# A change to a kernel

A Trainium2 kernel in raw Bass. Each change is traced through the code before it is run; then its result is given, and at the end why.

## The inputs

From the reference program:

~~~python
D_MODEL = 1024
BATCH = 1
SEQ = 1024
DEPTH = 1
CHUNK = 64
N_MIXERS = 3
N_HEADS = 16
HEAD_DIM = D_MODEL // N_HEADS
Q_BLOCK = 128
SG_CHUNK = 128
SG_WIDTH = D_MODEL
SG_GROUPS = 8
SG_GROUP_DIM = SG_WIDTH // SG_GROUPS
CONV_WIDTH = 31
D_FF = 4 * D_MODEL
N_A = (DEPTH + 2) // N_MIXERS
N_B = (DEPTH + 1) // N_MIXERS
N_C = DEPTH // N_MIXERS
EPS = 1e-6
D_MIX = D_MODEL
D_POOL = D_MIX // 4
POOL_WINDOWS = (2, 4, 8, 16)
N_POOL_GROUPS = len(POOL_WINDOWS)
POOL_GROUP = D_POOL // N_POOL_GROUPS
D_RWKV = D_MIX - D_POOL
HEAD_SIZE = 64
N_RWKV_HEADS = D_RWKV // HEAD_SIZE
D_DECAY_LORA = 64
D_AAA_LORA = 64
D_GATE_LORA = 128
D_RWKV_IN = 3 * D_RWKV + D_DECAY_LORA + D_AAA_LORA + D_GATE_LORA
D_IN = D_POOL + D_RWKV_IN
N_GROUPS = 4
EXPERTS_PER_GROUP = 8
N_EXPERTS = N_GROUPS * EXPERTS_PER_GROUP
TOP_K = 2
D_EXPERT = D_MODEL // 4
ROW_BLOCK = 128
LN_EPS = 1e-5
LNX_EPS = 64e-5
DEEPNORM_ALPHA = (2.0 * DEPTH) ** 0.25
DEEPNORM_BETA = (8.0 * DEPTH) ** -0.25
def setup_inputs(seed=0):
    out = dict(first_inputs(seed))
    for name, value in second_inputs(seed + 1).items():
        if name != "x":
            out[name + "_2"] = value
    return out
def setup_inputs(seed=0):
    import zlib
    import numpy as np
    out = dict(_drawn_inputs(seed))
    spreads = {}
    factors = {'norm_mix': 4.219,
     'fox_q_norm': 5.695,
     'fox_k_norm': 6.257,
     'a0_2': 4.622,
     'k_k_2': 23.644,
     'k_a_2': 3.193,
     'lnx_b_2': 28.92,
     'ln1_b_2': 3.768,
     'router_group_b_2': 4.998,
     'router_expert_b_2': 7.635,
     'ln2_b_2': 5.52,
     'w_up_2': 4.148,
     'lnx_g_2': 3.401}
    for name, (base, spread) in spreads.items():
        noise = np.random.default_rng([zlib.crc32(name.encode()), seed]).standard_normal(out[name].shape)
        drawn = base * np.exp(spread * noise) if base else spread * noise
        out[name] = __import__('jax').numpy.asarray(drawn.astype(out[name].dtype))
    for name, factor in factors.items():
        out[name] = (out[name] * factor).astype(out[name].dtype)
    return out
~~~

## The kernel

This version passes the check below. Parts that the changes do not touch are left out, as marked.

~~~python
from contextlib import ExitStack
import concourse.bass as bass
from concourse import mybir
F32 = mybir.dt.float32
BF16 = mybir.dt.bfloat16
I32 = mybir.dt.int32
U32 = mybir.dt.uint32
ALU = mybir.AluOpType
ACT = mybir.ActivationFunctionType
AX = mybir.AxisListType
P = 128
S = 1024
D = 1024
TT = S // P
KT = D // P
NB = 512
HEADS = 16
HD = D // HEADS
QKV = 3 * D
D_FF = 4 * D
FT = D_FF // P
EPS = 1e-6
class Scope:
    def __init__(self, nc, tag):
        self.nc, self.tag, self.stack = nc, tag, ExitStack()
    def __enter__(self):
        self.stack.__enter__()
        return self
    def __exit__(self, *a):
        return self.stack.__exit__(*a)
    def sb(self, name, shape, dt=F32):
        return self.stack.enter_context(self.nc.sbuf_tensor(f"{self.tag}_{name}", shape, dt))
    def ps(self, name, shape, dt=F32):
        return self.stack.enter_context(self.nc.psum_tensor(f"{self.tag}_{name}", shape, dt))
    def sem(self, name):
        handle = self.stack.enter_context(self.nc.semaphore(f"{self.tag}_{name}"))
        USED.append(handle)
        return handle
# ... lines 39 to 44 left out
        def _(pool):
            at = 0
            while at < len(numbers):
                end = at
                while end + 1 < len(numbers) and numbers[end + 1] == numbers[end] + 1:
                    end += 1
                pool.sem_clear(range(numbers[at], numbers[end] + 1))
                at = end + 1
def constants(nc, scope):
    ident = scope.sb("ident", [P, P])
    ones = scope.sb("ones", [P, P])
# ... lines 56 to 62 left out
        def _(pool):
            nc.gpsimd.memset(ident[:], 0.0).then_inc(cleared, 1)
            nc.gpsimd.memset(ones[:], 1.0).then_inc(cleared, 1)
            nc.gpsimd.memset(cumul[:], 1.0).then_inc(cleared, 1)
            nc.gpsimd.memset(ident16[:], 0.0).then_inc(cleared, 1)
            nc.gpsimd.memset(future16[:], 0.0).then_inc(cleared, 1)
            pool.wait_ge(cleared, 5)
            for m in (ident, ident16):
                nc.gpsimd.affine_select(out=m[:], in_=m[:], compare_op=ALU.not_equal, fill=1.0, base=0,
                                        pattern=[[-1, P]], channel_multiplier=1).then_inc(built, 1)
            nc.gpsimd.affine_select(out=cumul[:], in_=cumul[:], compare_op=ALU.is_ge, fill=0.0, base=0,
                                    pattern=[[1, P]], channel_multiplier=-1).then_inc(built, 1)
            nc.gpsimd.affine_select(out=future16[:], in_=future16[:], compare_op=ALU.is_ge, fill=-1e30, base=0,
                                    pattern=[[-1, P]], channel_multiplier=1).then_inc(built, 1)
            pool.wait_ge(built, 4)
    return ident, ones, cumul, ident16, future16
def column_sums(nc, acc, pmod, ones):
    for m in range(2 * KT):
# ... lines 81 to 86 stand in the diff
    nc.vector.tensor_tensor(modc[:, n, 0, :], pmod[:, KT:2 * KT], cols[:, bias + KT:bias + 2 * KT], ALU.add).then_inc(finished, 1)
    dve.wait_ge(finished, 2)
# ... lines 89 to 213 stand in the diff
    HPB = HN // HD
    PRODUCTS = ("m1", "m2", "m5", "m6", "m7", "m4", "m3")
    LAST_PAIR = ("m5", "m6", "m4", "m1", "m2", "m7", "m3")
    PARTS = ("c11", "u2", "u3", "u4", "c22", "c21", "c12")
    READS = {"m1": (), "m2": ("c11",), "m6": ("u2",), "m7": ("u3",), "m5": ("u4", "c22"), "m4": ("c21",), "m3": ("c12",)}
# ... lines 219 to 233 stand in the diff
        tokens, columns = s.sem("tokens"), s.sem("columns")
        prep, root, set_up, staged = (s.sem(n) for n in "prep root set_up staged".split())
        def order(i):
            return LAST_PAIR if i == 3 else PRODUCTS
        steps = [(c, i, name) for c in range(CHUNKS) for i in range(4) for name in order(i)]
        mm_at = {key: n + 1 for n, key in enumerate(steps)}
        bank_of = {key: n % 8 for n, key in enumerate(steps)}
        def part_at(c, i, name):
# ... lines 242 to 252 stand in the diff
                sp.dma_start(f_rows, fe).then_inc(f_out, 16)
                sp.wait_ge(f_out, 16)
                for c in range(2, CHUNKS):
                    sp.wait_ge(mm, 28 * (c - 1))
                    sp.dma_start(wq[:, c % 2, :, :], w_qkv[c]).then_inc(w_in[c % 2], 16)
            @block.tensor
            def _(pe):
                def product(c, i, name):
                    at = mm_at[c, i, name] - 1
                    if at >= 8:
# ... lines 263 to 265 left out
                        else:
                            pe.wait_ge(part, max(part_at(before[0], before[1], r) for r in READS[before[2]]))
# ... lines 268 to 276 stand in the diff
                               "m3": lambda k: S4[k][:, i * P:(i + 1) * P]}[name]
                    moving = {"m1": lambda k: B[:, k, 0:HN], "m2": lambda k: B[:, HK + k, 0:HN], "m5": lambda k: T1[:, k, :],
                              "m6": lambda k: T2[:, k, :], "m7": lambda k: B[:, k, HN:QN], "m4": lambda k: T4[:, k, :],
                              "m3": lambda k: B[:, HK + k, HN:QN]}[name]
                    for k in range(HK):
# ... lines 282 to 297 stand in the diff
            @block.scalar
            def _(act):
                def squares(c, i, name):
# ... lines 301 to 303 left out
                    act.wait_ge(part, part_at(c, i, name))
                    t2, n2 = BLOCKS_OF[name]
                    at = c * QN + n2 * HN
                    nc.scalar.activation(sq, main[:, i + 4 * t2, at:at + HN], ACT.Square).then_inc(squared, 1)
                def first(c, i):
                    act.wait_ge(mm, mm_at[c, i, "m1"])
                    if c or i:
# ... lines 311 to 316 stand in the diff
                        if c < NORMED:
                            for name in SQUARES:
                                squares(c, i, name)
                        if c == 0 and i == 0:
                            act.wait_ge(f_lin, 3)
                            nc.scalar.activation(fe, fe, ACT.Exp).then_inc(f_act, 1)
                            act.wait_ge(f_act, 1)
                            nc.scalar.activation(fe, fe, ACT.Ln, bias=1.0).then_inc(f_act, 1)
                        if c == NORMED and i == 0:
                            act.wait_ge(prep, 1)
                            nc.scalar.activation(norm, norm, ACT.Sqrt).then_inc(root, 1)
            @block.vector
            def _(dve):
                tt = nc.vector.tensor_tensor
                def token_sums():
                    A11, A12, A21, A22 = ([hT[:, k0 + k, t0:t0 + NB] for k in range(HK)]
                                          for t0, k0 in ((0, 0), (0, HK), (NB, 0), (NB, HK)))
                    return A11, A12, A21, A22
                def sum_rows(S, a, b, op):
                    for k in range(HK):
                        last = tt(S[k], a[k], b[k], op)
                    last.then_inc(tokens, 1)
                def column_sum(c, n):
                    B = wq[:, c % 2]
# ... lines 341 to 350 stand in the diff
                    t2, n2 = BLOCKS_OF[name]
                    at = c * QN + n2 * HN
                    return main[:, i + 4 * t2, at:at + HN]
                def add(c, i, name, out, product, other):
                    dve.wait_ge(mm, mm_at[c, i, product])
                    tt(out, ps[:, bank_of[c, i, product], 0:HN], other, ALU.add).then_inc(part, 1)
# ... lines 357 to 399 left out
                def mean_squares():
                    dve.wait_ge(summed, 16 * NORMED)
                    nc.vector.tensor_scalar(norm, ss[:, :, 0:2 * HEADS], 1.0 / HD, EPS, ALU.mult, ALU.add).then_inc(prep, 1)
                    nc.vector.memset(gain[:, 3:4], HD ** -0.5).then_inc(set_up, 1)
                    dve.wait_ge(gain_in, 32)
                    dve.wait_ge(set_up, 1)
                    nc.vector.scalar_tensor_tensor(out=gain[:, 2:3], in0=gain[:, 0:1], scalar=gain[:, 1:2], in1=gain[:, 3:4],
                                                   op0=ALU.mult, op1=ALU.mult).then_inc(set_up, 1)
# ... lines 408 to 423 stand in the diff
                    if c == 2:
                        dve.wait_ge(f_out, 16)
# ... lines 426 to 433 left out
                    if c + 1 == NORMED:
                        mean_squares()
# ... lines 436 to 441 stand in the diff
                    nc.gpsimd.tensor_tensor(q, q, norm[:, :, w * HEADS:w * HEADS + 2].unsqueeze(3).to_broadcast([P, TT, 2, HD]),
                                            ALU.mult).then_inc(staged, 1)
                pool.wait_ge(staged, 2)
# ... lines 445 to 476 left out
def stage_attention(nc, x, xres, qkv, norm, gain, tail, f_rows, w_ada, w_o, silu, ada_acc, ident, ident16, future16):
    first = attention_turns()
    with Scope(nc, "att") as s:
# ... lines 480 to 489 left out
        turn = s.ps("turn", [P, 2, NB])
# ... lines 491 to 495 left out
        turned = [s.sem("turned0"), s.sem("turned1")]
# ... lines 497 to 751 left out
QB = NB // 2
def finish_pass(nc, dve, C, gate, xres, t1, ended, base, copied):
    m1, m5, m6, m7, m2, m4, m3 = (C[:, i, :] for i in range(7))
# ... lines 755 to 759 left out
    def row(c, t, n, from_step):
        cs = slice(n * NB, (n + 1) * NB)
        dve.wait_ge(ended, from_step)
        scaled = step(nc.vector.tensor_tensor(c, c, gate[:, cs], ALU.mult))
# ... lines 764 to 793 left out
def stage_out_mlp(nc, main, tail, early, w1, w2, w_head, xres, ada_acc, b_ada, cols, modc, gates, ones, ident):
    HK = KT // 2
# ... lines 796 to 799 left out
    with Scope(nc, "mlp") as s:
# ... lines 801 to 803 left out
        ss = s.sb("ss", [P, TT, 2])
        st = s.sb("st", [P, 3, TT])
        ps = s.ps("ps", [P, 8, NB])
        w1s = early.rearrange("p (n k c) -> p n k c", n=2, k=KT)
        hT = main[:, :, 2 * D:3 * D]
        xn = w2s[:, 2:4, :, :].rearrange("p a f d -> p (a f) d")
# ... lines 810 to 813 left out
        sums = [w2s[:, n, :, :].rearrange("p a (b c) -> p (a b) c", c=NB) for n in range(2)]
        u2, u3, u4, c22 = (small[:, n, :] for n in range(4))
        T1, T2, T4 = (tail[:, n * D:(n + 1) * D].rearrange("p (k c) -> p k c", k=HK) for n in range(3))
# ... lines 817 to 822 left out
        brow_in, mm_mod, mm_gate, finished, gate_row = (s.sem(n) for n in "brow_in mm_mod mm_gate finished gate_row".split())
        mm, gated, added = s.sem("mm"), s.sem("gated"), s.sem("added")
        sq_done, var_ok, root, rstd_ok, xn_done, turned, h_taken = (
            s.sem(n) for n in "sq_done var_ok root rstd_ok xn_done turned h_taken".split())
# ... lines 827 to 829 left out
        up, down, taken, part, squared = s.sem("up"), s.sem("down"), s.sem("taken"), s.sem("part"), s.sem("squared")
        summed, tokens, made, whole, copied, ended = (
            s.sem(n) for n in "summed tokens made whole copied ended".split())
# ... lines 833 to 840 left out
        def bank(n, name):
            extra = 0 if n < 2 else min(2 * (n - 1), 8)
            return (7 * n + PRODUCTS.index(name) + extra) % 8
# ... lines 844 to 870 left out
        with nc.Block() as block:
# ... lines 872 to 912 left out
            def _(pe):
# ... lines 914 to 989 left out
                def down_product(g, j, name):
# ... lines 991 to 995 left out
                    T, S = down_sum[j % 2][0:3], down_sum[j % 2][3]
# ... lines 997 to 1221 left out
                def variance(half):
                    hs = slice(4 * half, 4 * half + 4)
                    dve.wait_ge(sq_done, 8 * half + 8)
                    nc.vector.tensor_tensor(st[:, 0, hs], ss[:, hs, 0], ss[:, hs, 1], ALU.add).then_inc(var_ok, 1)
                    dve.wait_ge(var_ok, 2 * half + 1)
                    nc.vector.tensor_scalar(st[:, 0, hs], st[:, 0, hs], 1.0 / D, EPS, ALU.mult, ALU.add).then_inc(var_ok, 1)
                def inverse_root(half):
                    hs = slice(4 * half, 4 * half + 4)
                    dve.wait_ge(root, half + 1)
                    nc.vector.reciprocal(st[:, 2, hs], st[:, 1, hs]).then_inc(rstd_ok, 1)
# ... lines 1232 to 1293 left out
        self.sem, self.names = sem, names.split()
# ... lines 1295 to 1314 left out
        ps = s.ps("ps", [P, 8, NB])
# ... lines 1316 to 1319 left out
        acc = main[:, 6:8, 0:PAD + S]
# ... lines 1321 to 1323 left out
        mm, copied, cleared, ended = s.sem("mm"), s.sem("copied"), s.sem("cleared"), s.sem("ended")
# ... lines 1325 to 1348 left out
            def _(pool):
                nc.gpsimd.memset(blank[:], 0.0).then_inc(blank_ready, 1)
# ... lines 1351 to 1471 left out
        half = s.sb("half", [P, 4])
# ... lines 1473 to 1511 left out
        w_in = [s.sem("w_in_r"), s.sem("w_in_k"), s.sem("w_in_v")]
# ... lines 1513 to 1544 left out
        def each_unit(eng, body, around_last=None):
# ... lines 1546 to 1555 left out
            def _(sp):
                for n in range(2):
                    sp.dma_start(main[:, :, D + n * NB:D + (n + 1) * NB], w_mix[n]).then_inc(mix_in, 16)
                for p in range(1, PAIRS):
                    for n in (1, 0, 2):
                        sp.wait_ge(pe_a.sem, pe_a.at((p - 1) * WPAIRS + WPAIRS - 1, "rkv"[n]))
                        sp.dma_start(ws[:, n, :, :], w_rkv[p][:, n, :, :]).then_inc(w_in[n], 16)
                        if n == 0:
                            sp.wait_ge(pe_a.sem, pe_a.at((p - 1) * WPAIRS + WPAIRS - 1, "g"))
                            sp.dma_start(up[:], lora_up[p]).then_inc(up_in, 16)
                sp.wait_ge(mix_in, 32)
                sp.wait_ge(pe_a.sem, pe_a.at(UNITS - 1, "g"))
                for n in range(2):
                    sp.dma_start(lora_in[:, n, :], ln_rows[n].partition_broadcast(P)).then_inc(rows_in, 16)
                sp.wait_ge(rows_in, 32)
# ... lines 1571 to 1820 left out
                    def copy(steps, dst, src):
                        nc.scalar.copy(dst, src).then_inc(steps.sem, 1)
                    def bank(b):
                        return ps[:, b, 0:UT]
# ... lines 1825 to 2094 left out
        hT = s.sb("hT", [P, 2, KT, P])
# ... lines 2096 to 2107 left out
        both = s.sb("both", [P, TT, EXPERTS])
        sums = s.sb("sums", [P, TT + 1, EXPERTS])
# ... lines 2110 to 2125 left out
        mm, mm_taken, v, root_ready, rooted, h_ready, h_out = (s.sem(n) for n in
                                                               "mm mm_taken vector_step root_ready rooted h_ready h_out".split())
        turned, taken, logit, lg_taken, both_ready, counted, pos_taken, total = (
            s.sem(n) for n in "turned taken logit lg_taken both_ready counted pos_taken total".split())
# ... lines 2130 to 2132 left out
            def _(sp):
                sp.dma_start(wr[:], w_router).then_inc(c_in, 16)
                sp.dma_start(br[:], b_router.partition_broadcast(P)).then_inc(c_in, 16)
                sp.dma_start(cnt[:], counts_in.partition_broadcast(P)).then_inc(c_in, 16)
                for n in range(AHEAD):
                    sp.dma_start(gu[n], w_gu[n]).then_inc(g_in, 16)
                    sp.dma_start(dn[n], w_d[n]).then_inc(g_in, 16)
                for t in range(TT):
                    sp.wait_ge(h_ready, t + 1)
                    sp.dma_start(h_dram[t * P:(t + 1) * P, :], hres[:, t, :]).then_inc(h_out, 16)
                sp.wait_ge(h_out, 16 * TT)
                sp.wait_ge(g_in, 32 * AHEAD)
# ... lines 2145 to 2151 left out
                def turn(t):
                    pe.wait_ge(h_ready, t + 1)
                    if t:
                        pe.wait_ge(taken, 2 * t)
                    for k in range(KT):
                        last = nc.tensor.transpose(ps[:, 4 + k // 4, (k % 4) * P:(k % 4 + 1) * P],
                                                   hres[:, t, k * P:(k + 1) * P], ident[:])
                    last.then_inc(turned, 1)
# ... lines 2160 to 2221 left out
            def _(pool):
                nc.gpsimd.iota(toki[:], pattern=[[P, TT]], base=0, channel_multiplier=1).then_inc(tok_ready, 1)
# ... lines 2224 to 2331 left out
def stage_experts_combine(nc, h_dram, w_gu, w_d, gu, dn, xg, over, tok_of_row, y_dram, room, rows, diag, hres, dest, wgt, ln_rows, out_rows,
                          ident):
    NW = 4
    RING = 4
    with Scope(nc, "ex") as s:
# ... lines 2337 to 2340 left out
        hT = s.sb("hT", [P, 2, 2, P])
# ... lines 2342 to 2345 left out
        ps = s.ps("ps", [P, 2 * RING, NB])
        px, pg, ph, py = (ps[:, 2 * n:2 * n + 2, :] for n in range(4))
# ... lines 2348 to 2354 left out
        w_in = [s.sem(f"w_in{n}") for n in range(NW)]
        x_in = [s.sem(f"x_in{n}") for n in range(NW)]
# ... lines 2357 to 2365 left out
        with nc.Block() as block:
# ... lines 2367 to 2592 left out
            def _(dve):
# ... lines 2594 to 2657 left out
                for t in range(TT):
                    dve.wait_ge(summed, t + 1)
                    nc.vector.tensor_tensor_reduce(out=hres[:, t, :], in0=ps[:, 2 * (t % RING):2 * (t % RING) + 2, :].rearrange("p a b -> p (a b)"),
                                                   in1=hres[:, t, :], scale=1.0, scalar=0.0, op0=ALU.add, op1=ALU.add,
                                                   accum_out=mv[:, t, 0:1]).then_inc(added, 1)
# ... lines 2663 to 2673 left out
def first_program(nc, A, scope, xres, f_rows, consts):
    ident, ones, cumul, ident16, future16 = consts
    main = scope.sb("main", [P, TT, QKV])
    gates = scope.sb("gates", [P, 2, D])
    modc = scope.sb("modc", [P, 2, 2, KT])
    cols = scope.sb("cols", [P, 9 * KT])
    silu = scope.sb("silu", [P, KT])
    norm = scope.sb("norm", [P, TT, 2 * HEADS])
    gain = scope.sb("gain", [P, 4])
# ... lines 2683 to 2691 stand in the diff
    early = scope.sb("early", [P, 8 * NB])
    stage_out_mlp(nc, main, tail, early[:], A["w1"], A["w2"], A["w_head"], xres, ada_acc, A["b_ada"], cols, modc, gates, ones, ident)
    return main, tail, early[:], gates, norm[:]
def second_program(nc, A, scope, main, tail, early, gates, norm, xres, h_dram, y_dram, out_rows, consts):
    ident, ones, cumul = consts[:3]
# ... lines 2697 to 2700 left out
            ps = x.ps("ps", [P, 8, NB])
# ... lines 2702 to 2719 left out
def layouts_second(np, I):
    wi = I["w_in_2"][0]
# ... lines 2722 to 2770 left out
def layouts_first(np, I):
    wi = I["fox_w_in"][0]
    return {
        "x": I["x"][0],
        "cols1": np.concatenate([col(I["c"][0]), col(I["b_ada"][0]), col(I["norm_mix"][0]), col(I["norm_mlp"][0])], axis=1),
# ... lines 2776 to 2782 stand in the diff
        "w1": chunks(I["w_mlp_in"][0], 2 * P),
        "w2": I["w_mlp_out"][0].reshape(FT, P, D),
    }
def kernel(**inputs):
# ... lines 2787 to 2789 left out
    I = {k: np.asarray(v) for k, v in inputs.items()}
    L = {**layouts_first(np, I), **layouts_second(np, I), **layouts_third(np, I)}
    nc = _bacc.Bacc("TRN2", target_bir_lowering=False, num_devices=1)
    arrays, A = {}, {}
    for name, a in L.items():
        a = np.ascontiguousarray(a)
        arrays[f"in_{name}"] = a
        A[name] = nc.dram_tensor(f"in_{name}", a.shape, mybir.dt.from_np(a.dtype), kind="ExternalInput").ap()
    out = nc.dram_tensor("out_0", (1, S, D), F32, kind="ExternalOutput").ap()
    h_rows = nc.dram_tensor("h_rows", (S, D), F32, kind="Internal").ap()
    f_rows = nc.dram_tensor("f_rows", (HEADS, S), F32, kind="Internal").ap()
    y_rows = nc.dram_tensor("y_rows", (ROWS, D), F32, kind="Internal").ap()
    USED.clear()
    with Scope(nc, "all") as g:
        consts = constants(nc, g)
        xres = g.sb("xres", [P, TT, D])
        main, tail, early, gates, norm = first_program(nc, A, g, xres, f_rows, consts)
# ... lines 2807 to 2810 left out
~~~

## The check

Each version is built for the chip and then run in the instruction-level simulator with its race detector on. The run must end, and the outputs must be finite and agree with the reference within bounds. A version can fail by a data race, a semaphore race, a deadlock, NaN or inf, wrong values, a read of memory that it has not written, or a refusal by the build. The simulator fills memory that was never written with NaN and refuses most reads of bytes that still belong to an earlier tile.

## Change 1, to the kernel above

~~~diff
--- before.py
+++ after.py
@@ -81,6 +81,20 @@
         last = nc.tensor.matmul(pmod[:, m:m + 1], lhsT=acc[m // KT][:, (m % KT) * P:(m % KT + 1) * P],
                                 rhs=ones[:, 0:1], start=True, stop=True)
     return last
+def turned_rows(bank):
+    by_piece = bank.rearrange("p (j g r) -> p r g j", j=4, g=4)
+    return by_piece[:, 0, 0:2, :], by_piece[:, 0, 2:4, :]
+def first_columns_of_modulation(nc, dve, bank, cols, modc, finished):
+    shift, scale = turned_rows(bank)
+    bias, norm = KT, 7 * KT
+    def two_rows(columns):
+        return columns.rearrange("p (g j) -> p g j", g=2)
+    nc.vector.tensor_tensor(two_rows(modc[:, 0, 1, :]), shift, two_rows(cols[:, bias:bias + KT]), ALU.add).then_inc(finished, 1)
+    nc.vector.tensor_tensor(two_rows(modc[:, 0, 0, :]), scale, two_rows(cols[:, bias + KT:bias + 2 * KT]), ALU.add).then_inc(finished, 1)
+    dve.wait_ge(finished, 2)
+    nc.vector.scalar_tensor_tensor(out=modc[:, 0, 0, :], in0=modc[:, 0, 0, :], scalar=1.0, in1=cols[:, norm:norm + KT],
+                                   op0=ALU.add, op1=ALU.mult).then_inc(finished, 1)
+    dve.wait_ge(finished, 3)
 def modulation_columns(nc, dve, pmod, cols, n, modc, finished):
     bias, norm = KT + 3 * n * KT, KT + (6 + n) * KT
     nc.vector.tensor_tensor(modc[:, n, 1, :], pmod[:, 0:KT], cols[:, bias:bias + KT], ALU.add).then_inc(finished, 1)
@@ -89,125 +103,11 @@
     nc.vector.scalar_tensor_tensor(out=modc[:, n, 0, :], in0=modc[:, n, 0, :], scalar=1.0, in1=cols[:, norm:norm + KT],
                                    op0=ALU.add, op1=ALU.mult).then_inc(finished, 1)
     dve.wait_ge(finished, 3)
-def stage_start(nc, x, cols1, w_ada, w_f, b_f, xres, main, modc, cols, silu, hT, wf, fb, wf_in, ones, ident):
+QN = 512
+def stage_norm_qkv(nc, x, cols1, w_ada, w_f, b_f, w_qkv, qk_gain, main, xres, modc, cols, silu, hT, wf, fb, ss, f_rows, gates, norm, gain, ident):
     HT = TT // 2
-    with Scope(nc, "start") as s:
-        xn = s.sb("xn", [P, TT, D])
-        ss = s.sb("ss", [P, TT])
-        st = s.sb("st", [P, 3, TT])
-        work = s.sb("work", [P, 2, KT])
-        pt = s.ps("pt", [P, 7, NB])
-        pmod = s.ps("pmod", [P, 2 * KT])
-        acc = main[:, 0:2, 2 * D:3 * D]
-        cols_in = s.sem("cols_in")
-        x_in = [s.sem("x_in0"), s.sem("x_in1")]
-        w_in = [s.sem(f"w_in{k}") for k in range(KT)]
-        silu_exp, silu_st, w_used, mm_mod, finished = (s.sem(n) for n in "silu_exp silu_st w_used mm_mod finished".split())
-        sq_done, var_ok, root, rstd_ok = s.sem("sq_done"), s.sem("var_ok"), s.sem("root"), s.sem("rstd_ok")
-        xn_done, turned, taken_a, taken_v = s.sem("xn_done"), s.sem("turned"), s.sem("taken_a"), s.sem("taken_v")
-        def half_of(half):
-            return slice(half * HT, (half + 1) * HT)
-        def bank(r):
-            return r % 7
-        def wait_taken(eng, r):
-            eng.wait_ge(taken_v if r % 2 else taken_a, r // 2 + 1)
-        with nc.Block() as block:
-            @block.sync
-            def _(sp):
-                sp.dma_start(cols[:], cols1).then_inc(cols_in, 16)
-                for half in range(2):
-                    sp.dma_start(xres[:, half_of(half), :], x[half * NB:(half + 1) * NB, :].rearrange("(t p) d -> p t d", p=P)
-                                 ).then_inc(x_in[half], 16)
-                for k in range(KT):
-                    sp.dma_start(main[:, k, 0:2 * D], w_ada[k * P:(k + 1) * P, 0:2 * D]).then_inc(w_in[k], 16)
-                sp.dma_start(wf[:], w_f).then_inc(wf_in, 16)
-                sp.dma_start(fb[:], b_f.rearrange("(h a) -> h a", a=1)).then_inc(wf_in, 16)
-            @block.scalar
-            def _(act):
-                act.wait_ge(cols_in, 16)
-                nc.scalar.activation(work[:, 0, :], cols[:, 0:KT], ACT.Exp, scale=-1.0).then_inc(silu_exp, 1)
-                for half in range(2):
-                    act.wait_ge(x_in[half], 16)
-                    for t in range(half * HT, (half + 1) * HT):
-                        nc.scalar.activation(xn[:, t, :], xres[:, t, :], ACT.Square, accum_out=ss[:, t:t + 1]).then_inc(sq_done, 1)
-                    act.wait_ge(var_ok, half + 1)
-                    nc.scalar.activation(st[:, 1, half_of(half)], st[:, 0, half_of(half)], ACT.Sqrt).then_inc(root, 1)
-                    act.wait_ge(rstd_ok, half + 1)
-                    for t in range(half * HT, (half + 1) * HT):
-                        nc.scalar.activation(xn[:, t, :], xres[:, t, :], ACT.Identity, scale=st[:, 2, t:t + 1]).then_inc(xn_done, 1)
-                act.wait_ge(finished, 3)
-                for r in range(0, 2 * KT, 2):
-                    half, c = r // KT, r % KT
-                    act.wait_ge(turned, r + 1)
-                    nc.scalar.activation(hT[:, c, half * NB:(half + 1) * NB], pt[:, bank(r), :], ACT.Identity,
-                                         scale=modc[:, 0, 0, c:c + 1], bias=modc[:, 0, 1, c:c + 1]).then_inc(taken_a, 1)
-                act.wait_ge(taken_a, KT)
-            @block.vector
-            def _(dve):
-                def variance(half):
-                    dve.wait_ge(sq_done, (half + 1) * HT)
-                    nc.vector.tensor_scalar(st[:, 0, half_of(half)], ss[:, half_of(half)], 1.0 / D, EPS, ALU.mult, ALU.add
-                                            ).then_inc(var_ok, 1)
-                def inverse_root(half):
-                    dve.wait_ge(root, half + 1)
-                    nc.vector.reciprocal(st[:, 2, half_of(half)], st[:, 1, half_of(half)]).then_inc(rstd_ok, 1)
-                def weigh(k, part):
-                    if part == 0:
-                        dve.wait_ge(w_in[k], 16)
-                    out, w = acc[:, part, :], main[:, k, part * D:(part + 1) * D]
-                    if k == 0:
-                        nc.vector.tensor_scalar(out, w, silu[:, 0:1], None, ALU.mult).then_inc(w_used, 1)
-                        return
-                    dve.wait_ge(w_used, 2 * k + part - 1)
-                    nc.vector.scalar_tensor_tensor(out=out, in0=w, scalar=silu[:, k:k + 1], in1=out,
-                                                   op0=ALU.mult, op1=ALU.add).then_inc(w_used, 1)
-                dve.wait_ge(silu_exp, 1)
-                nc.vector.tensor_scalar_add(work[:, 1, :], work[:, 0, :], 1.0).then_inc(silu_st, 1)
-                dve.wait_ge(silu_st, 1)
-                nc.vector.reciprocal(work[:, 0, :], work[:, 1, :]).then_inc(silu_st, 1)
-                dve.wait_ge(silu_st, 2)
-                nc.vector.tensor_tensor(silu[:], work[:, 0, :], cols[:, 0:KT], ALU.mult).then_inc(silu_st, 1)
-                dve.wait_ge(silu_st, 3)
-                variance(0)
-                inverse_root(0)
-                for k in range(KT):
-                    for part in range(2):
-                        weigh(k, part)
-                    if k == 1:
-                        variance(1)
-                    if k == 2:
-                        inverse_root(1)
-                dve.wait_ge(mm_mod, 1)
-                modulation_columns(nc, dve, pmod, cols, 0, modc, finished)
-                for r in range(1, 2 * KT, 2):
-                    half, c = r // KT, r % KT
-                    dve.wait_ge(turned, r + 1)
-                    nc.vector.tensor_scalar(hT[:, c, half * NB:(half + 1) * NB], pt[:, bank(r), :], modc[:, 0, 0, c:c + 1],
-                                            modc[:, 0, 1, c:c + 1], ALU.mult, ALU.add).then_inc(taken_v, 1)
-                dve.wait_ge(taken_v, KT)
-            @block.tensor
-            def _(pe):
-                def turn(r):
-                    half, c = r // KT, r % KT
-                    if r % KT == 0:
-                        pe.wait_ge(xn_done, (half + 1) * HT)
-                    if r >= 7:
-                        wait_taken(pe, r - 7)
-                    for j in range(HT):
-                        last = nc.tensor.transpose(pt[:, bank(r), j * P:(j + 1) * P], xn[:, half * HT + j, c * P:(c + 1) * P], ident[:])
-                    last.then_inc(turned, 1)
-                for r in range(7):
-                    turn(r)
-                for m in range(2 * KT):
-                    if m % KT == 0:
-                        pe.wait_ge(w_used, 2 * KT - 1 + m // KT)
-                    last = nc.tensor.matmul(pmod[:, m:m + 1], lhsT=acc[:, m // KT, (m % KT) * P:(m % KT + 1) * P],
-                                            rhs=ones[:, 0:1], start=True, stop=True)
-                last.then_inc(mm_mod, 1)
-                for r in range(7, 2 * KT):
-                    turn(r)
-QN = 512
-def stage_qkv(nc, hT, wf, fb, wf_in, w_qkv, qk_gain, main, sums, ss, f_rows, gates, norm, gain):
+    TB = 6
+    GW = P // 4
     CHUNKS = QKV // QN
     NORMED = 4
     HK, HN = KT // 2, QN // 2
@@ -219,15 +119,34 @@
     BLOCKS_OF = {"c11": (0, 0), "c22": (1, 1), "c21": (1, 0), "c12": (0, 1)}
     SQUARES = ("c11", "c22", "c21", "c12")
     with Scope(nc, "qkv") as s:
+        sums = xres
         wq = s.sb("wq", [P, 2, KT, QN])
         small = s.sb("small", [P, 2, HN])
         ps = s.ps("ps", [P, 8, NB])
         fx, fn, fe = (main[0:HEADS, n, D:2 * D] for n in (5, 6, 7))
+        fparts = main[:, 4, D:2 * D]
+        xn = main[:, :, 2 * D:3 * D]
+        sel = s.sb("sel", [P, HEADS])
+        sqsum = s.sb("sqsum", [P, TT])
+        st = s.sb("st", [P, 3, TT])
+        work = s.sb("work", [P, 2, KT])
+        silu_wide = gates[:, 0, 0:KT * GW].rearrange("p (k m) -> p k m", k=KT)
+        mod_rows = gates[:, 0, KT * GW:KT * GW + NB]
+        mod_bank, mod_turn_bank = 6, 7
         u2, u3 = small[:, 0, :], small[:, 1, :]
         sq, first_copy = gates[:, 1, 384:384 + HN], gates[:, 1, 640:640 + HN]
         S1, S2, S4 = ([sums[:, 2 * n + k // 2, (k % 2) * NB:(k % 2 + 1) * NB] for k in range(HK)] for n in range(3))
         T1, T2, T4 = (t.rearrange("p (k c) -> p k c", k=HK) for t in
                       (sums[:, 6, :], sums[:, 7, :], gates[:, 0, :]))
+        cols_in, wf_in = s.sem("cols_in"), s.sem("wf_in")
+        x_in = [s.sem(f"x_in{t}") for t in range(TT)]
+        ada_in = [s.sem(f"ada_in{k}") for k in range(KT)]
+        silu_exp, silu_st, table_in = s.sem("silu_exp"), s.sem("silu_st"), s.sem("table_in")
+        sq_act, sq_dve, var_ok, root_x, rstd_ok = (s.sem(n) for n in "sq_act sq_dve var_ok root_x rstd_ok".split())
+        xn_act, xn_dve, turned, taken_a, taken_v = (s.sem(n) for n in "xn_act xn_dve turned taken_a taken_v".split())
+        mm_mod, rows_act, rows_dve, rows_turned, finished = (s.sem(n) for n in "mm_mod rows_act rows_dve rows_turned finished".split())
+        shifted_a, shifted_v = s.sem("shifted_a"), s.sem("shifted_v")
+        mm_fp, f_copied, first_columns = s.sem("mm_fp"), s.sem("f_copied"), s.sem("first_columns")
         w_in = [s.sem("w_in0"), s.sem("w_in1")]
         gain_in, mm, taken, part, squared, summed = (s.sem(n) for n in "gain_in mm taken part squared summed".split())
         mm_f, f_act, f_lin, f_out = s.sem("mm_f"), s.sem("f_act"), s.sem("f_lin"), s.sem("f_out")
@@ -242,11 +161,22 @@
             return 7 * (4 * c + i) + PARTS.index(name) + 1
         def square_at(c, i, name):
             return 4 * (4 * c + i) + SQUARES.index(name) + 1
+        ON_ACT = (3, 5, 7)
+        ON_DVE = (0, 1, 2, 4, 6)
+        def half_of(half):
+            return slice(half * HT, (half + 1) * HT)
         with nc.Block() as block:
             @block.sync
             def _(sp):
-                for n in range(2):
-                    sp.dma_start(wq[:, n, :, :], w_qkv[n]).then_inc(w_in[n], 16)
+                sp.dma_start(cols[:], cols1).then_inc(cols_in, 16)
+                for t in range(TT):
+                    sp.dma_start(xres[:, t, :], x[t * P:(t + 1) * P, :]).then_inc(x_in[t], 16)
+                for k in range(KT):
+                    sp.dma_start(main[:, k, 0:2 * D], w_ada[k * P:(k + 1) * P, 0:2 * D]).then_inc(ada_in[k], 16)
+                sp.dma_start(wq[:, 0, :, :], w_qkv[0]).then_inc(w_in[0], 16)
+                sp.dma_start(wf[:], w_f).then_inc(wf_in, 16)
+                sp.dma_start(fb[:], b_f.rearrange("(h a) -> h a", a=1)).then_inc(wf_in, 16)
+                sp.dma_start(wq[:, 1, :, :], w_qkv[1]).then_inc(w_in[1], 16)
                 for h in range(2):
                     sp.dma_start(gain[h * HD:(h + 1) * HD, 0:2], qk_gain).then_inc(gain_in, 16)
                 sp.wait_ge(f_lin, 6)
@@ -268,9 +198,13 @@
                     t1, t2 = i * P, NB + i * P
                     B = wq[:, c % 2]
                     if name in ("m5", "m6", "m3", "m7"):
-                        pe.wait_ge(tokens, ("m5", "m6", "m3", "m7").index(name) + 1)
+                        pe.wait_ge(tokens, ("m5", "m6", "m7", "m3").index(name) + 1)
                     if name in ("m5", "m6", "m7", "m4"):
-                        pe.wait_ge(columns, 4 * c + ("m5", "m6", "m7", "m4").index(name) + 1)
+                        n = ("m5", "m6", "m7", "m4").index(name) + 1
+                        if c == 0:
+                            pe.wait_ge(first_columns, n)
+                        else:
+                            pe.wait_ge(columns, 4 * (c - 1) + n)
                     weights = {"m1": lambda k: hT[:, k, t1:t1 + P], "m2": lambda k: hT[:, HK + k, t1:t1 + P],
                                "m5": lambda k: S1[k][:, i * P:(i + 1) * P], "m6": lambda k: S2[k][:, i * P:(i + 1) * P],
                                "m7": lambda k: hT[:, k, t2:t2 + P], "m4": lambda k: hT[:, HK + k, t2:t2 + P],
@@ -282,16 +216,63 @@
                         last = nc.tensor.matmul(ps[:, bank_of[c, i, name], 0:HN], lhsT=weights(k), rhs=moving(k),
                                                 start=k == 0, stop=k == HK - 1)
                     last.then_inc(mm, 1)
-                pe.wait_ge(wf_in, 32)
-                for half in range(2):
-                    for k in range(KT):
-                        last = nc.tensor.matmul(ps[0:HEADS, 6 + half, :], lhsT=wf[:, k, :], rhs=hT[:, k, half * NB:(half + 1) * NB],
-                                                start=(k == 0), stop=(k == KT - 1))
-                last.then_inc(mm_f, 1)
+                def turn(r):
+                    half, c = r // KT, r % KT
+                    if c == 0:
+                        pe.wait_ge(xn_act, 2 * (half + 1))
+                        pe.wait_ge(xn_dve, 2 * (half + 1))
+                    if r >= TB:
+                        pe.wait_ge(taken_v if r % 2 else taken_a, (r - TB) // 2 + 1)
+                    for j in range(HT):
+                        last = nc.tensor.transpose(ps[:, r % TB, j * P:(j + 1) * P], xn[:, half * HT + j, c * P:(c + 1) * P], ident[:])
+                    last.then_inc(turned, 1)
+                def modulation(k):
+                    pe.wait_ge(ada_in[k], 16)
+                    for g in range(4):
+                        last = nc.tensor.matmul(ps[g * GW:(g + 1) * GW, mod_bank, :], lhsT=silu_wide[:, k, :],
+                                                rhs=main[:, k, g * NB:(g + 1) * NB], start=k == 0, stop=k == KT - 1)
+                    if k == KT - 1:
+                        last.then_inc(mm_mod, 1)
+                def forget_parts():
+                    pe.wait_ge(wf_in, 32)
+                    for half in range(2):
+                        for r in range(2):
+                            for g in range(4):
+                                k = 4 * r + g
+                                last = nc.tensor.matmul(ps[g * GW:(g + 1) * GW, 6 + half, :], lhsT=wf[:, k, :],
+                                                        rhs=hT[:, k, half * NB:(half + 1) * NB], start=r == 0, stop=r == 1)
+                    last.then_inc(mm_fp, 1)
+                def forget_sums():
+                    pe.wait_ge(f_copied, 1)
+                    for half in range(2):
+                        last = nc.tensor.matmul(ps[0:HEADS, 6 + half, :], lhsT=sel[:], rhs=fparts[:, half * NB:(half + 1) * NB],
+                                                start=True, stop=True)
+                    last.then_inc(mm_f, 1)
+                for r in range(2 * KT):
+                    turn(r)
+                pe.wait_ge(silu_st, 4)
+                for k in range(KT):
+                    modulation(k)
+                pe.wait_ge(rows_act, 1)
+                pe.wait_ge(rows_dve, 1)
+                for j in range(4):
+                    last = nc.tensor.transpose(ps[:, mod_turn_bank, j * P:(j + 1) * P], mod_rows[:, j * P:(j + 1) * P], ident[:])
+                last.then_inc(rows_turned, 1)
                 for c in range(CHUNKS):
                     pe.wait_ge(w_in[c % 2], 16 * (c // 2 + 1))
                     for i in range(4):
                         for name in order(i):
+                            if c == 0 and i == 0:
+                                if name == "m1":
+                                    pe.wait_ge(shifted_v, 3)
+                                    pe.wait_ge(shifted_a, 1)
+                                if name == "m2":
+                                    pe.wait_ge(shifted_v, len(ON_DVE))
+                                    pe.wait_ge(shifted_a, len(ON_ACT))
+                                if name == "m5":
+                                    forget_parts()
+                                if name == "m7":
+                                    forget_sums()
                             if (c, i, name) in steps[6:8]:
                                 pe.wait_ge(f_lin, 1)
                             product(c, i, name)
@@ -311,6 +292,45 @@
                         before = (4 * c + i - 1) // 4, (4 * c + i - 1) % 4
                         act.wait_ge(part, part_at(before[0], before[1], "u2"))
                     nc.scalar.copy(first_copy, ps[:, bank_of[c, i, "m1"], 0:HN]).then_inc(taken, 1)
+                act.wait_ge(cols_in, 16)
+                nc.scalar.activation(work[:, 0, :], cols[:, 0:KT], ACT.Exp, scale=-1.0).then_inc(silu_exp, 1)
+                nc.scalar.activation(st[:, 1, :], cols[:, 0:KT], ACT.Square).then_inc(table_in, 1)
+                act.wait_ge(table_in, 1)
+                nc.scalar.activation(st[:, 1, :], st[:, 1, :], ACT.Sqrt).then_inc(table_in, 1)
+                act.wait_ge(table_in, 2)
+                def square_x(t):
+                    act.wait_ge(x_in[t], 16)
+                    nc.scalar.activation(xn[:, t, :], xres[:, t, :], ACT.Square, accum_out=sqsum[:, t:t + 1]).then_inc(sq_act, 1)
+                def root_of(half):
+                    act.wait_ge(var_ok, half + 1)
+                    nc.scalar.activation(st[:, 1, half_of(half)], st[:, 0, half_of(half)], ACT.Sqrt).then_inc(root_x, 1)
+                def scale_x(t):
+                    nc.scalar.activation(xn[:, t, :], xres[:, t, :], ACT.Identity, scale=st[:, 2, t:t + 1]).then_inc(xn_act, 1)
+                square_x(0)
+                square_x(2)
+                root_of(0)
+                square_x(4)
+                act.wait_ge(rstd_ok, 1)
+                scale_x(0)
+                scale_x(2)
+                square_x(6)
+                root_of(1)
+                act.wait_ge(rstd_ok, 2)
+                scale_x(4)
+                scale_x(6)
+                for r in range(0, 2 * KT, 2):
+                    act.wait_ge(turned, r + 1)
+                    nc.scalar.copy(hT[:, r % KT, (r // KT) * NB:(r // KT + 1) * NB], ps[:, r % TB, :]).then_inc(taken_a, 1)
+                act.wait_ge(mm_mod, 1)
+                nc.scalar.copy(mod_rows[:, NB // 2:NB], ps[:, mod_bank, NB // 2:NB]).then_inc(rows_act, 1)
+                act.wait_ge(taken_a, KT)
+                act.wait_ge(taken_v, KT)
+                act.wait_ge(finished, 3)
+                for k in ON_ACT:
+                    nc.scalar.activation(hT[:, k, :], hT[:, k, :], ACT.Identity, scale=modc[:, 0, 0, k:k + 1],
+                                         bias=modc[:, 0, 1, k:k + 1]).then_inc(shifted_a, 1)
+                act.wait_ge(mm_fp, 1)
+                nc.scalar.copy(fparts, ps[:, 6:8, :].rearrange("p a b -> p (a b)")).then_inc(f_copied, 1)
                 for c in range(CHUNKS):
                     for i in range(4):
                         first(c, i)
@@ -341,10 +361,9 @@
                     B11, B12, B21, B22 = B[:, 0:HK, 0:HN], B[:, 0:HK, HN:QN], B[:, HK:KT, 0:HN], B[:, HK:KT, HN:QN]
                     if n == 0:
                         dve.wait_ge(w_in[c % 2], 16 * (c // 2 + 1))
-                    if c:
-                        dve.wait_ge(mm, mm_at[c - 1, 3, ("m5", "m6", "m7", "m4")[n]])
+                    dve.wait_ge(mm, mm_at[c - 1, 3, ("m5", "m6", "m7", "m4")[n]])
                     if n in (1, 3):
-                        dve.wait_ge(columns, 4 * c + (1 if n == 1 else 2))
+                        dve.wait_ge(columns, 4 * (c - 1) + (1 if n == 1 else 2))
                     out, a, b = ((T1, B12, B11), (T2, B22, T1), (B12, B22, B12), (T4, B21, T2))[n]
                     tt(out, a, b, ALU.subtract).then_inc(columns, 1)
                 def block_of(c, i, name):
@@ -408,16 +427,66 @@
                 def inverse_norms():
                     dve.wait_ge(root, 1)
                     nc.vector.reciprocal(norm, norm).then_inc(set_up, 1)
+                def square_x(t):
+                    dve.wait_ge(x_in[t], 16)
+                    nc.vector.tensor_tensor_reduce(out=xn[:, t, :], in0=xres[:, t, :], in1=xres[:, t, :], scale=1.0, scalar=0.0,
+                                                   op0=ALU.mult, op1=ALU.add, accum_out=sqsum[:, t:t + 1]).then_inc(sq_dve, 1)
+                def variance(half):
+                    dve.wait_ge(sq_act, 2 * (half + 1))
+                    dve.wait_ge(sq_dve, 2 * (half + 1))
+                    nc.vector.tensor_scalar(st[:, 0, half_of(half)], sqsum[:, half_of(half)], 1.0 / D, EPS, ALU.mult, ALU.add
+                                            ).then_inc(var_ok, 1)
+                def inverse_root(half):
+                    dve.wait_ge(root_x, half + 1)
+                    nc.vector.reciprocal(st[:, 2, half_of(half)], st[:, 1, half_of(half)]).then_inc(rstd_ok, 1)
+                    dve.wait_ge(rstd_ok, half + 1)
+                def scale_x(t):
+                    nc.vector.tensor_scalar(xn[:, t, :], xres[:, t, :], st[:, 2, t:t + 1], None, ALU.mult).then_inc(xn_dve, 1)
+                dve.wait_ge(silu_exp, 1)
+                nc.vector.tensor_scalar_add(work[:, 1, :], work[:, 0, :], 1.0).then_inc(silu_st, 1)
+                dve.wait_ge(silu_st, 1)
+                nc.vector.reciprocal(work[:, 0, :], work[:, 1, :]).then_inc(silu_st, 1)
+                dve.wait_ge(silu_st, 2)
+                tt(silu[:], work[:, 0, :], cols[:, 0:KT], ALU.mult).then_inc(silu_st, 1)
+                tt(silu_wide, work[:, 0, :].unsqueeze(2).to_broadcast([P, KT, GW]),
+                   cols[:, 0:KT].unsqueeze(2).to_broadcast([P, KT, GW]), ALU.mult).then_inc(silu_st, 1)
+                nc.vector.tensor_reduce(sel[:], ident[:].rearrange("p (g h) -> p h g", g=4)[:, 0:HEADS, :], AX.X, ALU.add
+                                        ).then_inc(silu_st, 1)
+                square_x(1)
+                square_x(3)
+                variance(0)
+                square_x(5)
+                inverse_root(0)
+                scale_x(1)
+                scale_x(3)
+                square_x(7)
+                variance(1)
+                inverse_root(1)
+                scale_x(5)
+                scale_x(7)
+                for r in range(1, 2 * KT, 2):
+                    dve.wait_ge(turned, r + 1)
+                    nc.vector.tensor_copy(hT[:, r % KT, (r // KT) * NB:(r // KT + 1) * NB], ps[:, r % TB, :]).then_inc(taken_v, 1)
+                dve.wait_ge(mm_mod, 1)
+                nc.vector.tensor_copy(mod_rows[:, 0:NB // 2], ps[:, mod_bank, 0:NB // 2]).then_inc(rows_dve, 1)
+                dve.wait_ge(rows_turned, 1)
+                first_columns_of_modulation(nc, dve, ps[:, mod_turn_bank, :], cols, modc, finished)
+                dve.wait_ge(taken_a, KT)
+                dve.wait_ge(taken_v, KT)
+                for k in ON_DVE:
+                    nc.vector.tensor_scalar(hT[:, k, :], hT[:, k, :], modc[:, 0, 0, k:k + 1], modc[:, 0, 1, k:k + 1],
+                                            ALU.mult, ALU.add).then_inc(shifted_v, 1)
+                dve.wait_ge(shifted_v, len(ON_DVE))
+                dve.wait_ge(shifted_a, len(ON_ACT))
                 A11, A12, A21, A22 = token_sums()
                 sum_rows(S1, A21, A22, ALU.add)
                 dve.wait_ge(tokens, 1)
                 sum_rows(S2, S1, A11, ALU.subtract)
+                dve.wait_ge(mm_fp, 1)
+                sum_rows(A21, A11, A21, ALU.subtract)
                 dve.wait_ge(tokens, 2)
                 sum_rows(S4, A12, S2, ALU.subtract)
-                for n in range(4):
-                    column_sum(0, n)
                 dve.wait_ge(mm_f, 1)
-                sum_rows(A21, A11, A21, ALU.subtract)
                 gates_step = log_gates()
                 next(gates_step)
                 for c in range(CHUNKS):
@@ -436,6 +505,16 @@
                 dve.wait_ge(part, 28 * CHUNKS)
             @block.gpsimd
             def _(pool):
+                B = wq[:, 0]
+                B11, B12, B21, B22 = B[:, 0:HK, 0:HN], B[:, 0:HK, HN:QN], B[:, HK:KT, 0:HN], B[:, HK:KT, HN:QN]
+                pool.wait_ge(w_in[0], 16)
+                pool.wait_ge(finished, 3)
+                nc.gpsimd.tensor_tensor(T1, B12, B11, ALU.subtract).then_inc(first_columns, 1)
+                pool.wait_ge(first_columns, 1)
+                nc.gpsimd.tensor_tensor(T2, B22, T1, ALU.subtract).then_inc(first_columns, 1)
+                nc.gpsimd.tensor_tensor(B12, B22, B12, ALU.subtract).then_inc(first_columns, 1)
+                pool.wait_ge(first_columns, 2)
+                nc.gpsimd.tensor_tensor(T4, B21, T2, ALU.subtract).then_inc(first_columns, 1)
                 pool.wait_ge(set_up, 3)
                 for w in range(2):
                     q = main[:, :, w * D:w * D + P].rearrange("p t (h d) -> p t h d", d=HD)
@@ -2683,9 +2762,9 @@
     ss = gates[:, 1, 0:3 * TT * HEADS].rearrange("p (t h) -> p t h", t=TT)
     with Scope(nc, "h1") as h:
         hT = h.sb("hT", [P, KT, S])
-        wf, fb, wf_in = h.sb("wf", [P, KT, HEADS]), h.sb("fb", [HEADS, 1]), h.sem("wf_in")
-        stage_start(nc, A["x"], A["cols1"], A["w_ada"], A["w_f"], A["b_f"], xres, main, modc, cols, silu, hT, wf, fb, wf_in, ones, ident)
-        stage_qkv(nc, hT, wf, fb, wf_in, A["w_qkv"], A["qk_gain"], main, xres, ss, f_rows, gates, norm[:], gain)
+        wf, fb = h.sb("wf", [P, KT, P // 4]), h.sb("fb", [HEADS, 1])
+        stage_norm_qkv(nc, A["x"], A["cols1"], A["w_ada"], A["w_f"], A["b_f"], A["w_qkv"], A["qk_gain"], main, xres, modc, cols, silu, hT,
+                       wf, fb, ss, f_rows, gates, norm[:], gain, ident)
     tail = scope.sb("tail", [P, 7 * NB])
     ada_acc = [gates[:, 0, :], tail[:, 0:D], tail[:, D:2 * D], gates[:, 1, :]]
     stage_attention(nc, A["x"], xres, main, norm, gain, tail, f_rows, A["w_ada"], A["w_o"], silu, ada_acc, ident, ident16, future16)
@@ -2776,7 +2855,7 @@
         "w_ada": I["w_ada"][0],
         "b_ada": I["b_ada"][0],
         "w_qkv": chunks(wi[:, :QKV], QN),
-        "w_f": wi[:, QKV:].reshape(KT, P, HEADS).transpose(1, 0, 2),
+        "w_f": np.pad(wi[:, QKV:].reshape(KT, P, HEADS).transpose(1, 0, 2), ((0, 0), (0, 0), (0, P // 4 - HEADS))),
         "b_f": I["fox_b_f"][0],
         "qk_gain": np.stack([I["fox_q_norm"][0], I["fox_k_norm"][0]], axis=1),
         "w_o": chunks(I["fox_w_out"][0], P),
~~~

### Trace

1. Hunks in order.
 - New helpers `turned_rows` and `first_columns_of_modulation` read one PSUM bank and write `modc[:, 0]`.
 - `stage_start` is removed with its scope, its `pt`/`pmod` banks and its semaphores.
 - `stage_norm_qkv` sets `sums = xres` and adds `fparts`, `xn`, `sel`, `sqsum`, `st`, `work`, `silu_wide`, `mod_rows` and about 40 semaphores.
 - SP loads everything. PE's `tokens` order changes, and chunk 0 waits on `first_columns`.
 - PE gains `turn`, `modulation`, `forget_parts` and `forget_sums`.
 - ACT and DVE gain normalisation, copies and shifts. `columns` counts from chunk 1.
 - GpSimd builds the first column sums.
 - `wf` is padded to 32 columns.

2. Space, since the total is near the limit.
 - Constants: 3 x 512 plus two 16-bit tiles of 256 (by name) = 2048. `xres` 32768, `main` 98304, `gates` 8192, small persistent tiles 1488. Subtotal 142800.
 - `hT` 32768, `wf` 1024, `fb` 4, `wq` 32768, `small` 2048, new tiles 64+32+96+64 = 256. Total 211668.
 - The Trainium skill's SBUF page gives about 208 KiB usable. About 1.2 KB remains, more than padding of the small tiles takes. PSUM is one tile of 8 banks. It fits, narrowly.

3. Normalisation.
 - ACT squares t = 0, 2, 4, 6 and DVE t = 1, 3, 5, 7. `variance(0)` waits `sq_act` 2 and `sq_dve` 2, which are t = 0..3; `variance(1)` waits 4 and 4.
 - `st[:, 1, :]` is first a scratch for loading the Sqrt table, closed by `act.wait_ge(table_in, 2)`.
 - Does `scale_x` overwrite a square still being written? `rstd_ok` 1 follows `root_x` 1, `var_ok` 1 and both square counts. The second half runs the same way. DVE waits its own `rstd_ok` before using the scalar. Closed.

4. Turns.
 - `turn(0)` waits `xn_act` 2 and `xn_dve` 2; `turn(8)` waits 4 and 4.
 - Six banks are used. r = 6 waits `taken_a` 1 (r = 0); r = 11 waits `taken_v` 3 (r = 5); r = 15 waits `taken_v` 5 (r = 9). Even r goes to ACT, odd to DVE, so banks 0..5 split by parity.

5. Modulation matmul.
 - `silu_wide[:, k, :]` is [128, 32]. Output rows 32g..32g+31 of bank 6 receive columns g*512..g*512+511. All 128 partitions are written.
 - Four groups are open in one bank, each with `start=k == 0`. Does a later start destroy an earlier group? The skill's PSUM page limits the clear to the quadrants written, and each g owns one quadrant. Column tiles at 0/32/64/96 are legal there.
 - `silu_wide` is the fourth `silu_st` increment; PE waits 4.

6. Copy of bank 6. Both ACT and DVE wait `mm_mod` 1. ACT reads `ps[:, mod_bank, NB // 2:NB]` and DVE `ps[:, mod_bank, 0:NB // 2]`, and nothing orders these two reads.
 - Bytes are disjoint, both in PSUM and in `mod_rows`, and neither access writes PSUM. As a memory race this is nothing.
 - The skill's PSUM page says that on silicon two reads by different engines in one bank and quadrant collide. Whether the simulator's detector treats two reads as a conflict is not stated. This stays open as the main risk.

7. Turned rows.
 - PE waits `rows_act` and `rows_dve`, then writes bank 7: column j*128+q of partition p holds `mod_rows[q, j*128+p]`.
 - With q = 32g+r and r = 0, the value is modulation column (4g+j)*128+p. Groups 0..1 give shift k = 0..7 and groups 2..3 give scale.
 - `bias` = 8 and `norm` = 56 equal those of `modulation_columns` for n = 0. Each tensor_tensor has one PSUM input.

8. Shifts. Both engines wait `taken_a` 8 and `taken_v` 8 and `finished` 3. `m1` reads k = 0..3: `shifted_v` 3 covers 0, 1, 2 and `shifted_a` 1 covers 3. `m2` waits 5 and 3, covering all. Closed.

9. Aliases in `xres` and `gates`.
 - GpSimd writes T1 (`xres` slot 6) after `finished` 3. That follows `rows_turned`, which follows every turn, which follows every `scale_x` read.
 - T4 covers `gates[:, 0, :]`, with `silu_wide` at 0:256 and `mod_rows` at 256:768. Their PE readers precede `rows_turned`. Closed.
 - `fparts` is `main[:, 4, D:2 * D]`, former `w_ada` data, last read before `mm_mod`; `fx`, `fn`, `fe` use slots 5 to 7.

10. First columns on GpSimd.
 - Increments are T1 = 1, T2 = 2, B12 = 3, T4 = 4. PE maps m5, m6, m7, m4 to 1, 2, 3, 4.
 - Could B12's increment satisfy `pool.wait_ge(first_columns, 2)` before T2 ends? The TensorE page says queues are FIFO per core, but by the GPSIMD page completion needs all eight cores. Each core does its 16 partitions of T2 before B12, so B12's completion implies T2's. Closed.
 - B12 is rewritten after T1 has read it, by the wait on 1. Chunk 1 reuses T1 after `mm` of m5 in chunk 0, whose PE wait included `first_columns`.
 - The `columns` base 4*(c-1) agrees on both sides, provided the left-out loop calls start at chunk 1, as the removed explicit call for 0 implies.

11. Tokens. S1 = 1, S2 = 2, A21 = 3, S4 = 4; PE's list m5, m6, m7, m3 matches. A21 is overwritten after `mm_fp` 1, when `forget_parts` has read all of `hT`; `m1` and `m2` read only the first token half. S2 and S4 wait on their inputs.

12. Forget gate.
 - Before m5, `forget_parts` uses k = 4r+g, covering 0..7, in banks 6 and 7. Bank 7's DVE read precedes `shifted_v`; bank 6's copies were waited.
 - ACT copies both banks to `fparts`, fully written since `wf` is zero-padded. `sel[p, h]` is 1 where p % 32 = h, so the sum is right.
 - Is `sel` ready, being `silu_st` 5 while PE waits 4? PE also waits `rows_dve`, a later DVE instruction, and the Vector queue is strict FIFO. DVE's own waits on `xn_dve`-dependent turns lie between. Closed.
 - PE's m3 and the next m1 take banks 6 and 7 after `f_lin` 1.

13. Deadlock. PE reaches `forget_parts` after the shifts; ACT then copies; DVE supplies tokens 1 and 2 before waiting `mm_fp`, then 3 and 4 before `mm_f`. PE needs tokens 1 and 2, `first_columns` 2 and `f_copied` before issuing `mm_f`. No cycle. SP's early transfers have no waits.

14. Weighing. Counts, aliases and index maps close. The riskiest access is the unordered pair of reads of bank 6 in step 6, two reads of disjoint bytes, each closed against PE by `mm_mod` and by `rows_act`/`rows_dve`. A bank-conflict report there is the leading way to fail; a narrow space margin comes after. The forecast is a pass, with that reservation.

Verdict before the run: it passes the check (chance of passing: 64 in 100).

### Result

The version failed with a data race.

~~~text
PsumBankConflict: PSUM bank conflict (core 0): Activation READ(qkv_ps) and the earlier DVE READ(qkv_ps) both use PSUM bank 6, partitions 0-31, and nothing orders them: the earlier instruction is DVE instruction #30 and engine Activation is only synchronized with DVE instructions through #26.
Prior Instruction I-1672 : DVE TensorCopy wait:S[qkv_mm_mod]>=1 out=[dt.float32@all_gates_set+256:[[2048, 128], [1, 256]]] in=[dt.float32@qkv_ps_set+3072:[[4096, 128], [1, 256]]]  update:S[qkv_rows_dve]++1
Current Instruction I-1344 : ACT TensorCopy wait:S[qkv_mm_mod]>=1 out=[dt.float32@all_gates_set+512:[[2048, 128], [1, 256]]] in=[dt.float32@qkv_ps_set+3328:[[4096, 128], [1, 256]]]  update:S[qkv_rows_act]++1
~~~

## Trying a fix

Step 6 of the trace found this fault: ACT I-1344 and DVE I-1672 are its two `mod_bank` copies, unordered after `qkv_mm_mod`. DVE #30 needs an edge to ACT, synchronized only through #26; waiting on `rows_dve` supplies it and keeps both half copies.

~~~diff
--- before.py
+++ after.py
@@ -323,4 +323,5 @@
                     nc.scalar.copy(hT[:, r % KT, (r // KT) * NB:(r // KT + 1) * NB], ps[:, r % TB, :]).then_inc(taken_a, 1)
                 act.wait_ge(mm_mod, 1)
+                act.wait_ge(rows_dve, 1)
                 nc.scalar.copy(mod_rows[:, NB // 2:NB], ps[:, mod_bank, NB // 2:NB]).then_inc(rows_act, 1)
                 act.wait_ge(taken_a, KT)
~~~

`rows_dve` reaches 1 only when the DVE copy completes, so the two reads of bank 6 no longer overlap. DVE reaches that copy without needing `rows_act`, and ACT has already issued its turn copies, so no cycle arises. No count or space changes. Bank 7 passes from DVE to ACT through `finished`. The remaining risk is a second fault that this early stop hid, in the first column sums, the forget gate or left-out lines. Chance of passing: 77 in 100.

The patched version passed the check.

The run confirms that one wait orders the two reads of bank 6, and no second fault showed; the patched version was not run on a chip. The patch cures the fault and gives up the overlap of the two half copies, while both engines still copy. ACT's `mm_mod` wait is now redundant, since DVE waits for it before raising `rows_dve`. A DVE wait on `rows_act` is the mirror-image place to mend.

## Why change 1 failed

The deciding rule is in the Trainium skill's PSUM page: two engines may not use one bank and quadrant at once, reads against reads and disjoint columns included. Before the change, DVE alone read the modulation bank `pmod`, in `modulation_columns`, so `mm_mod` was enough.

A chip would be at risk too: the same page measured ScalarE reads against VectorE reads in one bank and quadrant raising `PSUM_COLLISION`, with mostly wrong data for the readers. That applies when they overlap in time, which one common semaphore invites. This kernel on a chip: not run.

The trace in hindsight. Step 6 went wrong. It found the exact pair, noted that "nothing orders these two reads" and cited the page's rule, then treated the reads as harmless to memory and left the checker's view open; step 14 forecast a pass. It assumed that disjoint bytes and read-only access might escape. The check's wording lists a data race without naming PSUM bank conflicts; the result shows that it counts one as a data race. The PSUM page names reads against reads, so the printed code and rule were enough to show the hazard.

Step 14 says the reads are "closed against PE"; that is true but does not order ACT against DVE.

To carry over. When a change lets two engines use one PSUM bank, as when ScalarE and VectorE share its evacuation, check that a wait orders the two accesses, reads included, or that they use different banks or quadrants; disjoint columns and a shared producer semaphore do not separate them.
